# A change to a kernel

A Trainium2 kernel in raw Bass. Each change is traced through the code before it is run; then its result is given, and at the end why.

## The inputs

From the reference program:

~~~python
D_MODEL = 1024
BATCH = 1
SEQ = 256
DEPTH = 2
D_MIX = D_MODEL
D_FF = 2816
NORM_EPS = 1e-6
CONV_W = 4
A_WIDTH = 384
A_HEADS = 6
A_HEAD_DIM = A_WIDTH // A_HEADS
LRU_C = 8.0
B_WIDTH = 384
B_HEADS = 6
B_HEAD_DIM = B_WIDTH // B_HEADS
B_GROUPS = 2
B_STATE = 128
B_CHUNK = 128
B_CONV_DIM = B_WIDTH + 2 * B_GROUPS * B_STATE
B_IN = B_WIDTH + B_CONV_DIM + B_HEADS
C_WIDTH = 256
C_GROUPS = 4
C_GROUP_DIM = C_WIDTH // C_GROUPS
C_CHUNK = 128
IN_COLS = 2 * A_WIDTH + B_IN + 2 * C_WIDTH
DEPTH_2 = 1
SSM_WIDTH = D_MODEL // 2
SSM_GROUP = 16
SSM_GROUPS = SSM_WIDTH // SSM_GROUP
SSM_STATE = 64
DT_MIN = 1e-3
DT_MAX = 1e-1
CONV_CH = D_MODEL // 2
CONV_K = 3
HEAD_DIM = 64
N_HEADS = (D_MODEL // 2) // HEAD_DIM
N_KV_HEADS = 2
GQA = N_HEADS // N_KV_HEADS
ATTN_WIDTH = N_HEADS * HEAD_DIM
KV_WIDTH = N_KV_HEADS * HEAD_DIM
CMP_BLOCK = 32
SEL_BLOCK = 64
N_SELECT = 16
WINDOW = 512
CMP_HIDDEN = 256
Q_CHUNK = 64
FORCE_SCORE = 1e4
NSA_BRANCHES = 3
MIX_BRANCHES = 3
RMS_EPS = 1e-6
def setup_inputs(seed=0):
    out = dict(first_inputs(seed))
    for name, value in second_inputs(seed + 1).items():
        if name != "x":
            out[name + "_2"] = value
    return out
def setup_inputs(seed=0):
    import zlib
    import numpy as np
    out = dict(_drawn_inputs(seed))
    spreads = {}
    factors = {'lru_b_r': 26.412,
     'lru_b_i': 8.0,
     'sgu_ln_g': 3.511,
     'sgu_ln_b': 8.0,
     'mix_norm_g_2': 5.507,
     'ssm_lam_re_2': 200.0,
     'q_norm_g_2': 64.0,
     'k_norm_g_2': 64.0,
     'cmp_pe_2': 49.232,
     'ffn_norm_g_2': 45.578,
     'ssm_lam_im_2': 64.0,
     'ssm_b_re_2': 64.0,
     'ssm_b_im_2': 64.0,
     'ssm_c_re_2': 64.0,
     'ssm_c_im_2': 64.0,
     'ssm_d_2': 4.507,
     'ssm_log_dt_2': 64.0,
     'ssm_w_glu_2': 3.823,
     'cmp_w1_2': 4.454,
     'cmp_w2_2': 4.01}
    for name, (base, spread) in spreads.items():
        noise = np.random.default_rng([zlib.crc32(name.encode()), seed]).standard_normal(out[name].shape)
        drawn = base * np.exp(spread * noise) if base else spread * noise
        out[name] = jnp.asarray(drawn.astype(out[name].dtype))
    for name, factor in factors.items():
        out[name] = (out[name] * factor).astype(out[name].dtype)
    return out
~~~

## The kernel

This version passes the check below. Parts that the changes do not touch are left out, as marked.

~~~python
import concourse.bass as bass
from concourse import mybir
from concourse.alu_op_type import AluOpType as ALU
from contextlib import ExitStack
F32 = mybir.dt.float32
F32R = mybir.dt.float32r
ACT = mybir.ActivationFunctionType
AX = mybir.AxisListType
P = 128
S = 256
T = S // P
D = 1024
# ... lines 13 to 23 left out
HEADS = 6
HD = 64
# ... lines 26 to 45 left out
D_ROUNDS = D_MIXED + 16
D_CONV = [D_ROUNDS + c for c in (0, 1, 2, 4, 5, 6, 7, 9, 10, 11, 12, 14)]
D_B = [D_ROUNDS + c for c in (3, 8, 13, 18)]
E_CHUNK = [D_MIXED + c for c in (2, 5, 8, 11, 12, 13, 14, 15)] + [D_ROUNDS + c for c in (15, 16, 17, 19, 20, 21, 22, 23, 24)]
# ... lines 50 to 73 left out
PN, NPN = columns(("cw", 12), ("ssm_d", 4), ("lre", 16), ("lim", 16), ("ldt", 16), ("c", 1024), ("q_g", HD),
                  ("k_g", 3 * HD), ("pe", 32), ("w2", 4 * HD), ("ffn_g", KD))
class Signal:
# ... lines 77 to 80 left out
    def inc(self, ins):
        ins.then_inc(self.sem, 1)
        self.k += 1
    def wait(self, eng, k):
        eng.wait_ge(self.sem, self.base + k)
# ... lines 86 to 98 left out
BANKED = (["zdt0", "zdt1"] + [f"xbc{b}" for b in XBC_ORDER] + ["rec0", "cs", "rec1", "rec2", "gate0", "xtok0", "xtok1", "csb0", "csb1", "csb2", "gate1"]
          + [f"lru{b}" for b in range(AB)] + ["csb3", "csb4", "csb5", "gate2", "uv0", "uv1", "sgu0", "sgu1"]
          + ["ybt0", "ybt1", "ybt2", "yct0", "yct1"])
JOBS = ["zdt0", "cbt", "cs", "xtok0", "xtok1", "csb0", "csb1", "csb2", "lru0", "lru1", "lru2", "csb3", "csb4", "csb5"]
JOBS += ["uv0"] + [f"y{h}" for h in range(HEADS)] + ["sgu0", "sgu1", "ybt0", "ybt1", "ybt2", "yct0", "yct1"]
JOB = {name: k + 1 for k, name in enumerate(JOBS)}
BANK = {name: k % 4 for k, name in enumerate(BANKED)}
BY_DVE = ["cs", "xtok0", "xtok1"] + [f"csb{h}" for h in range(HEADS)] + ["sgu0", "sgu1"]
BY_ACT = [name for name in BANKED[:BANKED.index("sgu0")] if name not in BY_DVE and name[:3] not in ("rec", "xbc")]
# ... lines 108 to 116 stand in the diff
SCORES, INPUTS, TURNED, CHANNEL = [(len(BANKED2) + k) % 4 for k in range(4)]
SPARE = 4
for _r in range(ROUNDS):
    _turn = [f"pt{_r - 1}"] if _r else []
    _new = [f"sc{_r}", f"bu{_r}"]
    _channel = [f"cv{_r}"] if _r < 12 else [f"e{_r - 4}"]
    _cmp = [["pct"], ["co0", "co1"]] if _r == 0 else [[], []]
# ... lines 124 to 126 left out
    BY_ACT2 += _turn + _new[:1] + _cmp[0] + (_channel if _r >= 12 or _r % 3 == 0 else []) + _cmp[1]
    BY_DVE2 += ([f"bu{_r + 1}"] if _r + 1 < ROUNDS else []) + (_channel if _r < 12 and _r % 3 else [])
# ... lines 129 to 133 left out
BY_ACT2 += _tail
BY_DVE2 += _ots
JOBS2 += ["pt15", "pv15", "y515"] + _ots
_late = []
for _i in range(KD):
    _gates = [f"g{_i}{_b}" for _b in range(3) if (_i, _b) not in EARLY]
    _late += _gates + [f"lin{_i}", f"br{_i}"]
    BY_ACT2 += _gates
    BY_DVE2 += [f"lin{_i}", f"br{_i}"]
BANKED2 += _late
BANK2.update((_name, [TURNED, SCORES, INPUTS, CHANNEL][_k % 4]) for _k, _name in enumerate(_late))
JOB2 = {name: k + 1 for k, name in enumerate(JOBS2)}
def block_program(nc, stream, x_in, pf_a, pf_b, pm, pm2, out):
    ctx = ExitStack()
    with ctx:
# ... lines 149 to 156 left out
        xn = sb("xn", [P, T, D])
# ... lines 158 to 165 left out
        par = sb("par", [P, NPM])
        ident = sb("ident", [P, P])
        upper = sb("upper", [P, S])
        maskadd = sb("maskadd", [P, S])
# ... lines 170 to 179 left out
        def m1(name, shape, dt=F32):
            return scope.enter_context(nc.sbuf_tensor(name, shape, dt))
# ... lines 182 to 205 left out
        dm = m1("dm", [P, 2, 3, 384])
        yb = m1("yb", [P, T, BW])
        yc = m1("yc", [P, T, CW])
        vx = m1("vx", [P, T, CW])
        lnm = m1("lnm", [P, 2, T])
        scope.close()
# ... lines 212 to 228 stand in the diff
        pc = m1("pc", [P, T, 8, 16])
        ce = m1("ce", [P, T, 8, 8])
        cst = m1("cst", [P, 8])
        table = [m1("table", [P, 2, 2, S]), par[:, NPN:NPN + 4 * S].rearrange("p (a b n) -> p a b n", a=2, b=2)]
        frac = m1("frac", [P, 2, S])
        v2, g2 = m1("v2", [P, 2, S]), m1("g2", [P, 2, S])
        rotated = m1("rotated", [P, 2, 2, 2, S])
# ... lines 236 to 238 left out
        mask8 = m1("mask8", [P, 8])
        cmask = m1("cmask", [P, T, 2, 8])
        ngate = m1("ngate", [P, T * 24])
        s5p = m1("s5p", [P, 8, 16])
        qk_ms, qk_rstd = m1("qk_ms", [P, 24]), m1("qk_rstd", [P, 24])
        kc_st = m1("kc_st", [P, 2])
# ... lines 245 to 250 stand in the diff
        xc = v2[:, :, :].rearrange("p w (j n) -> p w j n", j=16)
        hid = g2
        minus_cre = par[:, NPN + 4 * S:NPN + 6 * S]
        sq = sm[:, :, :, :].rearrange("p t b n -> p t (b n)")
        vcs = sm[:, 1, :, :].rearrange("p b (h n) -> p (b h) n", h=4)
        scope.close()
        ohi, olo = sb("ohi", [P, 4, S], F32R), sb("olo", [P, 4, S], F32R)
        gx = sb("gx", [P, 4, S])
        gates32 += [gx[:, j, :] for j in range(3)] + [xn[:, t, 512:768] for t in range(T)]
# ... lines 260 to 335 left out
        vrstd = mixsig("vrstd", T)
        vln = mixsig("vln", T)
        yc_ready = mixsig("yc", T)
        wst = mixsig("wst", 1)
        vstep = mixsig("vstep", VSTEPS)
        def one(name):
            s = Signal(sem("n_" + name), 0)
# ... lines 343 to 352 stand in the diff
        def chunk(tensor, place, c, n=1):
            at = place.slot(c)
            assert at + n <= RING
            return tensor[:, at * CH:(at + n) * CH]
        def used(place, c):
            return slice(0, place.widths.get(c, CH))
        def split_hi(act, place, cs):
            for c in cs:
                cols = used(place, c)
                act.wait_ge(arrived[place.slot(c)], place.loaded(c))
                act.wait_ge(consumed, place.count(c))
                nc.scalar.activation(chunk(whi, place, c)[:, cols], chunk(raw, place, c)[:, cols], ACT.Copy).then_inc(hi_ready, 1)
        def split_lo(dve, place, cs):
            for c in cs:
                cols = used(place, c)
                dve.wait_ge(hi_ready, place.count(c))
                nc.vector.tensor_tensor(chunk(wlo, place, c)[:, cols], chunk(raw, place, c)[:, cols], chunk(whi, place, c)[:, cols].bitcast(F32),
                                        ALU.subtract).then_inc(lo_ready, 1)
        def split_lo_pool(pool, place, cs):
            pool.wait_ge(lo_ready, place.count(cs[0] - 1))
            for c in cs:
                cols = used(place, c)
                pool.wait_ge(hi_ready, place.count(c))
                nc.gpsimd.tensor_tensor(chunk(wlo, place, c)[:, cols], chunk(raw, place, c)[:, cols], chunk(whi, place, c)[:, cols].bitcast(F32),
                                        ALU.subtract).then_inc(lo_ready, 1)
# ... lines 378 to 381 left out
        def bc(ap, n):
            return ap.unsqueeze(2).broadcast_to([P, ap.shape[1], n])
# ... lines 384 to 412 left out
        def high(act, q, g, granules):
            for i in granules:
                act.wait_ge(xt_ready, q * 8 + (i + 1))
                for a in range(2):
                    bank, t, k = granule(i, a)
                    ins = nc.scalar.activation(xhi[:, k, t * P:(t + 1) * P], bank, ACT.Identity, scale=g[:, k:k + 1])
                ins.then_inc(xhi_ready, 1)
        def low(dve, q, g, granules):
            for i in granules:
                dve.wait_ge(xhi_ready, q * 8 + (i + 1))
                for a in range(2):
                    bank, t, k = granule(i, a)
                    ins = nc.vector.scalar_tensor_tensor(out=xlo[:, k, t * P:(t + 1) * P], in0=bank, scalar=g[:, k:k + 1],
                                                         in1=xhi[:, k, t * P:(t + 1) * P].bitcast(F32), op0=ALU.mult, op1=ALU.subtract)
                ins.then_inc(xlo_ready, 1)
# ... lines 428 to 433 left out
        def mean_square(parts, t, out, done, eps):
            nc.vector.scalar_tensor_tensor(out=out[:, t:t + 1], in0=parts[:, 2 * t:2 * t + 1], scalar=eps, in1=parts[:, 2 * t + 1:2 * t + 2],
                                           op0=ALU.add, op1=ALU.add).then_inc(done, 1)
# ... lines 437 to 442 left out
        def weighted(dve, p, t, g, parts):
            for h in parts:
                dve.wait_ge(pss_ready, p * 2 * T + (2 * t + h + 1))
                nc.vector.tensor_tensor(xn[:, t, halves_of(h)], acc[:, t, halves_of(h)], g[:, halves_of(h)], ALU.mult).then_inc(upd_ready, 1)
# ... lines 447 to 461 left out
        def scales(dve, q, t):
            dve.wait_ge(rstd_ready, q * T + (t + 1))
            nc.vector.tensor_scalar(rdiag[:, t, :], ident[:, :], xrstd[:, t:t + 1], None, ALU.mult).then_inc(xn_ready, 1)
# ... lines 465 to 564 left out
        def ffn_pe(pe, n, q, place, turns):
# ... lines 566 to 593 left out
            def down(at, j, c, hidden):
# ... lines 595 to 597 left out
                for t in range(T):
                    for h in range(2):
                        cols = halves_of(h)
# ... lines 601 to 603 left out
            def first_down(at, c, hidden):
# ... lines 605 to 607 left out
                for t in range(T):
                    for h in range(2):
                        cols = halves_of(h)
# ... lines 611 to 645 left out
        def ffn_act(act, n, q, place, following):
# ... lines 647 to 650 left out
            def head_high(t):
                act.wait_ge(ht_ready, n * T + (t + 1))
                nc.scalar.activation(hhi[:, 0:2, t * P:(t + 1) * P], W[t][:, 0:S].rearrange("p (j n) -> p j n", j=2), ACT.Copy).then_inc(hth_ready, 1)
# ... lines 654 to 663 left out
            nc.scalar.activation(rrow[:, :], W[3][:, 0:S], ACT.Copy).then_inc(row_copied, 1)
# ... lines 665 to 677 left out
        def ffn_dve(dve, n, q, place, following):
# ... lines 679 to 682 left out
            def head_low(t):
                dve.wait_ge(hth_ready, n * T + (t + 1))
                nc.vector.tensor_tensor(hlo[:, 0:2, t * P:(t + 1) * P], W[t][:, 0:S].rearrange("p (j n) -> p j n", j=2),
                                        hhi[:, 0:2, t * P:(t + 1) * P].bitcast(F32), ALU.subtract).then_inc(hlo_ready, 1)
            def tile(m, b, j, at, c, split, free=None):
# ... lines 688 to 703 left out
                nc.vector.tensor_tensor(hlo[:, j % 4, :], h32[:, j % 2, :], hhi[:, j % 4, :].bitcast(F32), ALU.subtract).then_inc(hlo_ready, 1)
# ... lines 705 to 729 left out
        def bank(name, cols=slice(0, 512)):
            return W[BANK[name]][:, cols]
        def begin(pe, banked, name):
# ... lines 733 to 738 left out
            elif before[:3] == "xbc":
                xbc_conv.wait(pe, XBC_ORDER.index(int(before[3:])) + 1)
            elif before in BY_ACT:
                evac.wait(pe, BY_ACT.index(before) + 1)
            elif before in BY_DVE:
                vec.wait(pe, BY_DVE.index(before) + 1)
            else:
                y_lo.wait(pe, Y_ORDER.index(before) + 1)
        def mix_pe(pe, q, r, place, turns):
            def done(name, ins):
                job.inc(ins)
                assert job.k == JOB[name], name
# ... lines 751 to 795 left out
            nc.tensor.matmul(bank("cs", slice(0, HEADS)), tri, ad[:, 0, :], start=True, stop=True)
            nc.tensor.matmul(bank("cs", slice(8, 8 + HEADS)), ones, ad[:, 0, :], start=True, stop=False)
            done("cs", nc.tensor.matmul(bank("cs", slice(8, 8 + HEADS)), tri, ad[:, 1, :], start=False, stop=True))
# ... lines 799 to 828 left out
            for h in range(HEADS):
                g = h // 3
                m_ready.wait(pe, g + 1)
                w, cols = dm[:, g, h % 3], slice(h * HD, (h + 1) * HD)
# ... lines 833 to 858 left out
            for i, k in enumerate(OUT_ORDER[:-HELD]):
# ... lines 860 to 866 left out
                for t in range(T):
                    for h in range(2):
                        cols = slice(h * 512, (h + 1) * 512)
# ... lines 870 to 875 left out
        def mix_act(act, place):
            def emptied(name, ins):
                evac.inc(ins)
                assert BY_ACT[evac.k - 1] == name, name
# ... lines 880 to 888 left out
            def decays(g):
                vec.wait(act, BY_DVE.index(f"csb{3 * g + 2}") + 1)
# ... lines 891 to 930 left out
            evac.wait(act, BY_ACT.index(f"lru{AB - 1}") + 1)
# ... lines 932 to 939 left out
            evac.wait(act, BY_ACT.index("gate2") + 1)
# ... lines 941 to 974 left out
        def mix_dve(dve, place):
            def step(ins):
                vstep.inc(ins)
                vstep.wait(dve, vstep.k)
            def conv(out_, bank_, w, b, done):
                step(nc.vector.tensor_scalar(out_, bank_, w[:, 3:4], b, ALU.mult, ALU.add))
                for late in range(1, 4):
                    ins = nc.vector.scalar_tensor_tensor(out=out_[:, late:], in0=bank_[:, 0:S - late], scalar=w[:, 3 - late:4 - late], in1=out_[:, late:],
# ... lines 983 to 989 left out
            def emptied(name, ins):
                vec.inc(ins)
                assert BY_DVE[vec.k - 1] == name, name
# ... lines 993 to 1021 left out
            for t in range(T):
                ins = nc.vector.scalar_tensor_tensor(out=ad[:, t, :], in0=sp_[:, t * HEADS:(t + 1) * HEADS], scalar=-1.0, in1=ea[:, :], op0=ALU.mult, op1=ALU.mult)
# ... lines 1024 to 1032 left out
            job.wait(dve, JOB["cs"])
            emptied("cs", nc.vector.tensor_scalar(ncs[:, :, :], bank("cs", slice(0, 16)).rearrange("p (t h) -> p t h", t=T)[:, :, 0:HEADS], -1.0, None, ALU.mult))
# ... lines 1035 to 1072 left out
            for t in range(T):
                evac.wait(dve, BY_ACT.index(f"uv{t}") + 1)
# ... lines 1075 to 1098 left out
        def bank2(name, cols=slice(0, 512)):
            return W[BANK2[name]][:, cols] if BANK2[name] < SPARE else acc[:, 1, 512:D][:, cols]
        def begin2(pe, name):
            i = BANKED2.index(name)
            before = [other for other in BANKED2[:i] if BANK2[other] == BANK2[name]][-1:]
            if before:
                before = before[0]
                if before in BY_ACT2:
                    evac2.wait(pe, BY_ACT2.index(before) + 1)
                else:
                    vec2.wait(pe, BY_DVE2.index(before) + 1)
        def nkeys(t):
            return (t + 1) * P
        def mix2_pe(pe, q, r, place, turns):
            def done(name, ins):
                job2.inc(ins)
                assert JOBS2[job2.k - 1] == name, (name, JOBS2[job2.k - 1])
# ... lines 1116 to 1143 left out
            done("q0", tokens("q0", 0, D_Q, 512, first=True))
# ... lines 1145 to 1154 left out
            done("kv0", tokens("kv0", 0, D_KV, 512))
# ... lines 1156 to 1158 left out
            def early(*js):
                for j in js:
                    channels(f"e{j}", E_CHUNK[j])
            def compress(w, half):
                if half == 0:
                    begin2(pe, f"hid{w}")
                    xc_ready.wait(pe, w + 1)
# ... lines 1166 to 1172 left out
            for w in range(2):
                for half in range(2):
                    compress(w, half)
                    early(2 * w + half)
            for w in range(2):
                begin2(pe, f"hidt{w}")
                evac2.wait(pe, BY_ACT2.index(f"hid{w}") + 1)
                for b in range(2):
                    m = nc.tensor.transpose(bank2(f"hidt{w}", slice(b * 16, b * 16 + 16)), hid[0:16, w, b * P:(b + 1) * P], ident[0:16, 0:16])
                done(f"hidt{w}", m)
            early(4)
            for w in range(2):
                begin2(pe, f"cmp{w}")
                evac2.wait(pe, BY_ACT2.index(f"hidt{w}") + 1)
                for b in range(2):
                    hidden = hidT[:, b, :] if w == 0 else pcT[:, b, :]
                    m = nc.tensor.matmul(bank2(f"cmp{w}", slice(0, HD))[0:16 if w == 0 else P], hidden, par[:, PN["w2"]][:, (2 * w + b) * HD:(2 * w + b + 1) * HD],
                                         start=b == 0, stop=b == 1)
                done(f"cmp{w}", m)
            early(5)
            qn_ready.wait(pe, T)
            for t in range(T):
                for b in range(2):
                    name = f"qt{t}{b}"
# ... lines 1197 to 1220 stand in the diff
            wc_ready.wait(pe, 1)
            def scores(r):
                h, t = r // 2, r % 2
                begin2(pe, f"sc{r}")
# ... lines 1225 to 1231 stand in the diff
                c = D_B[r // 4]
                begin2(pe, f"bu{r}")
                pe.wait_ge(lo_ready, place.count(c))
                for i in range(2):
                    at = slice((r % 4 * 2 + i) * P, (r % 4 * 2 + i + 1) * P)
                    m = product(bank2(f"bu{r}", slice(i * S, (i + 1) * S)), chunk(whi, place, c)[:, at], chunk(wlo, place, c)[:, at],
                                y5hi[:, r // 4, :], y5lo[:, r // 4, :], True, True)
                if r % 4 == 3:
                    m[-1].then_inc(consumed, 1)
                else:
                    done(f"bu{r}", m[-1])
            def states_out(pair):
                rot_ready.wait(pe, 2 * pair + 2)
                k = pair // 2
                if pair % 2 == 0 and k >= 2:
                    y5sum.wait(pe, k - 1)
                for i in range(4):
                    for r in (2 * pair, 2 * pair + 1):
                        cre, cim = [par[:, PN["c"]][:, (2 * r + j) * 32:(2 * r + j + 1) * 32] for j in range(2)]
                        left = (cre, cim, cim, minus_cre[:, r * 32:(r + 1) * 32])[i]
                        at = 32 * (r % 4)
                        m = nc.tensor.matmul(acc[at:at + 32, 1, k % 2 * S:(k % 2 + 1) * S], left, rotated[:, r % 2, i // 2, i % 2, :], start=i == 0, stop=i == 3)
                done(f"y5{2 * pair + 1}", m)
            def turn(r):
                t = r % 2
                begin2(pe, f"pt{r}")
                evac2.wait(pe, BY_ACT2.index(f"sc{r}") + 1)
                for b in range(2):
                    for k in range(t + 1):
                        m = nc.tensor.transpose(bank2(f"pt{r}", slice((b * 2 + k) * P, (b * 2 + k + 1) * P)), sm[:, r % 2, b, k * P:(k + 1) * P], ident[:, :])
                done(f"pt{r}", m)
            def compressed():
                begin2(pe, "pct")
                pc_ready.wait(pe, T)
                for t in range(T):
                    m = nc.tensor.transpose(bank2("pct", slice(t * P, (t + 1) * P)), pc[:, t, :, :].rearrange("p h n -> p (h n)"), ident[:, :])
                done("pct", m)
            def compressed_values(t):
                begin2(pe, f"co{t}")
                evac2.wait(pe, BY_ACT2.index("pct") + 1)
                vec2.wait(pe, BY_DVE2.index("cmp1") + 1)
                done(f"co{t}", nc.tensor.matmul(bank2(f"co{t}"), pcT[:, t, :], vcs.rearrange("p h n -> p (h n)"), start=True, stop=True))
            def values(r):
                h, t = r // 2, r % 2
                evac2.wait(pe, BY_ACT2.index(f"pt{r}") + 1)
                if r % 4 == 0 and r >= 8:
                    combined.wait(pe, r // 4 - 1)
                for b in range(2):
                    at = r // 4 % 2 * 512 + h % 2 * S + t * P + b * HD
                    for k in range(t + 1):
                        m = nc.tensor.matmul(acc[:, 0, at:at + HD], pT[:, r % 2, (b * 2 + k) * P:(b * 2 + k + 1) * P], xn[:, k, 768 + b * P + (h // 4) * HD:768 + b * P + (h // 4 + 1) * HD],
                                             start=k == 0, stop=k == t)
                done(f"pv{r}", m)
# ... lines 1285 to 1308 left out
            combined.wait(pe, 4)
# ... lines 1310 to 1314 left out
            for i in range(KD):
# ... lines 1316 to 1318 left out
                for name, c, left, right in ((f"lin{i}", LATE[f"lin{i}"], (y5hi, y5lo), (y5hi, y5lo)), (f"br{i}", LATE[f"br{i}"], (cvhi, cvlo), (ohi, olo))):
                    begin2(pe, name)
                    pe.wait_ge(lo_ready, place.count(c))
                    if i == 0:
                        y5_split.wait(pe, 4)
                        cv_split.wait(pe, 4)
                        vec2.wait(pe, BY_DVE2.index("ot3") + 1)
# ... lines 1326 to 1331 left out
            for k in range(KD - HELD):
# ... lines 1333 to 1336 left out
                for t in range(T):
                    for h in range(2):
                        cols = slice(h * 512, (h + 1) * 512)
# ... lines 1340 to 1347 left out
        def mix2_act(act, place):
            def emptied(name, ins):
                evac2.inc(ins)
                assert BY_ACT2[evac2.k - 1] == name, (name, BY_ACT2[evac2.k - 1])
            def projected(c):
                act.wait_ge(consumed, place.count(c) + RING)
            def copy(name, o, i):
                emptied(name, nc.scalar.activation(o, i, ACT.Copy))
            split_hi(act, place, [4, 5])
            def turns(g):
                if g:
                    tab.wait(act, 4 * g - 2)
                for i in range(2):
                    tab_k.inc(nc.scalar.activation(frac[:, i, :], tokens_f[:, :], ACT.Identity, scale=s5p[:, 2, 2 * g + i:2 * g + i + 1], bias=magic[:, 0:1]))
                tab_k.wait(act, 4 * g + 2)
                for i in range(2):
                    tab_k.inc(nc.scalar.activation(frac[:, i, :], frac[:, i, :], ACT.Identity, bias=magic[:, 1:2]))
            def tables(g):
                o = table[g % 2]
                if g == 1:
                    wc_ready.wait(act, 1)
# ... lines 1369 to 1373 left out
                tab.wait(act, 4 * g + 2)
                tab.inc(nc.scalar.activation(o[:, :, 0, :], o[:, :, 0, :], ACT.Square))
                tab.wait(act, 4 * g + 3)
# ... lines 1377 to 1383 left out
            for i in range(4):
                w, h = i // 2, i % 2
                projected(D_KVC + i)
                for p in range(2):
                    rows = slice(p * HD, (p + 1) * HD)
                    src = bank2(f"kvc{i}", slice(0, S))[rows].rearrange("d (b j p) -> d j b p", b=8, p=2)[:, :, :, p]
                    ins = nc.scalar.activation(xc[rows, w, :, h * 8:h * 8 + 8], src, ACT.Copy)
# ... lines 1391 to 1395 left out
            def inputs(b):
                projected(D_U + b)
                copy(f"u{b}", uT[:, b, :], bank2(f"u{b}", slice(0, S)))
                split_hi(act, place, [15 + b])
            act.wait_ge(par_loaded, 3 * 16)
            s5a.inc(nc.scalar.activation(s5p[:, 0, :], par[:, PN["ldt"]], ACT.Exp))
            s5v.wait(act, 2)
            s5a.inc(nc.scalar.activation(s5p[:, 3, :], s5p[:, 1, :], ACT.Exp))
            inputs(0)
            s5v.wait(act, 3)
            s5a.inc(nc.scalar.activation(s5p[:, 4, :], s5p[:, 2, :], ACT.Sin, scale=TWO_PI))
            s5a.inc(nc.scalar.activation(s5p[:, 5, :], s5p[:, 2, :], ACT.Sin, scale=TWO_PI / 2))
# ... lines 1408 to 1411 left out
            for w in range(2):
                xc32.wait(act, w + 1)
                xcs.inc(nc.scalar.activation(xchi[:, w], xc[:, w], ACT.Copy))
            masks.inc(nc.scalar.activation(identr[:, :], ident[:, :], ACT.Copy))
            masks.inc(nc.scalar.activation(maskr[:, :], y5t[:, 0:P], ACT.Copy))
# ... lines 1417 to 1419 left out
            copy("kv0", xn[:, 0, 512:], bank2("kv0"))
            split_hi(act, place, range(18, 21))
            projected(D_KV + 3)
            copy("kv1", xn[:, 1, 512:], bank2("kv1"))
            split_hi(act, place, [21])
            projected(D_U3)
            copy("u3", uT[:, 3, :], bank2("u3", slice(0, S)))
            split_hi(act, place, [22])
            evac2.wait(act, evac2.k)
            for b in range(4):
                ucopy.inc(nc.scalar.activation(y5hi[:, b, :], uT[:, b, :], ACT.Copy))
            def early(*js):
                for j in js:
                    projected(E_CHUNK[j])
                    copy(f"e{j}", gates32[j], bank2(f"e{j}", slice(0, S)))
                    if not 8 <= j < 12:
                        split_hi(act, place, [E_CHUNK[j] + 6])
            for w in range(2):
                split_hi(act, place, [c + 6 for c in W1_CHUNK[4 * w:4 * w + 2]])
                early(2 * w)
                projected(W1_CHUNK[4 * w + 3])
                emptied(f"hid{w}", nc.scalar.activation(hid[0:16, w, :], bank2(f"hid{w}", slice(0, S))[0:16], ACT.Gelu_apprx_tanh))
                split_hi(act, place, [c + 6 for c in W1_CHUNK[4 * w + 2:4 * w + 4]])
                early(2 * w + 1)
            for w in range(2):
                job2.wait(act, JOB2[f"hidt{w}"])
                src = bank2(f"hidt{w}", slice(0, 32)).rearrange("p (b n) -> p b n", b=2)
                if w == 0:
                    copy("hidt0", hidT[:, :, :], src)
                else:
# ... lines 1450 to 1467 stand in the diff
            early(7)
            def turned_back(p):
                job2.wait(act, JOB2[f"pt{p}"])
                if p >= 2:
                    job2.wait(act, JOB2[f"pv{p - 2}"])
                nb = p % 2 + 1
                src = bank2(f"pt{p}").rearrange("p (b n) -> p b n", b=2)[:, :, 0:nb * P]
                dst = pT[:, p % 2, :].rearrange("p (b n) -> p b n", b=2)[:, :, 0:nb * P]
                copy(f"pt{p}", dst, src)
            def s5_gelu(k):
                y5sum.wait(act, k + 1)
                y5g.inc(nc.scalar.activation(y5t[:, :], y5t[:, :], ACT.Gelu_apprx_tanh))
                y5g.wait(act, k + 1)
                y5_hi.inc(nc.scalar.activation(y5hi[:, k, :], y5t[:, :], ACT.Copy))
            for r in range(ROUNDS):
# ... lines 1483 to 1485 left out
                smax.wait(act, r + 1)
                for b in range(2):
                    ins = nc.scalar.activation(sm[:, t, b, 0:nkeys(t)], bank2(f"sc{r}", slice(b * S, b * S + nkeys(t))), ACT.Exp,
                                               bias=nm[:, t, b:b + 1], accum_out=rs[:, r // 4 % 2, h % 2, t, b:b + 1])
                emptied(f"sc{r}", ins)
                if 3 <= r <= 12 and r % 3 == 0:
                    vec2.wait(act, BY_DVE2.index(f"cv{r - 1}") + 1)
                    cv_hi.inc(nc.scalar.activation(cvhi[:, r // 3 - 1, :], cvt[:, :], ACT.Copy))
                if r == 0:
                    job2.wait(act, JOB2["pct"])
                    copy("pct", pcT[:, :, :].rearrange("p t n -> p (t n)"), bank2("pct", slice(0, S)))
# ... lines 1497 to 1500 left out
                if r >= 12:
                    early(r - 4)
                elif r % 3 == 0:
# ... lines 1504 to 1506 left out
                    copy(f"cv{r}", cc[:, :], bank2(f"cv{r}", slice(0, S)))
                if r == 0:
                    for i in range(T):
                        job2.wait(act, JOB2[f"co{i}"])
                        copy(f"co{i}", otok[:, i, :], bank2(f"co{i}"))
# ... lines 1512 to 1515 left out
            early(12, 13)
            s5_gelu(3)
            early(14, 15, 16)
            for b in range(4):
                job2.wait(act, JOB2[f"ot{b}"])
                o_hi.inc(nc.scalar.activation(ohi[:, b, :], bank2(f"ot{b}", slice(0, S)), ACT.Copy))
# ... lines 1522 to 1545 left out
        def mix2_pool(pool):
# ... lines 1547 to 1549 left out
            s5m.wait(pool, 1)
            mean_pow(rstds[:, :, 0:8], means[:, :, 0:8], 8)
            s5m.wait(pool, 2)
            mean_pow(rstds[:, :, 8:12], means[:, :, 8:12], 4)
            coef_ready.wait(pool, 1)
            def step(ins):
                pool_step.inc(ins)
                pool_step.wait(pool, pool_step.k)
# ... lines 1558 to 1567 left out
            s5m.wait(pool, 3)
            nrm.inc(nc.gpsimd.tensor_tensor(kc_st[0:16, 1:2], kc_st[0:16, 0:1], halves[0:16, 0:1], ALU.pow))
            step(tt(cim, b3, d3, ALU.add))
            step(tt(d3, a3, small[:, 0:1].unsqueeze(2).broadcast_to([P, 16, 32]), ALU.mult))
            step(tt(d3, d3, d3, ALU.add))
            wc_ready.inc(nc.gpsimd.tensor_copy(cre, a3))
            for r in range(ROUNDS):
                cosr, sinr = [table[r // 2 % 2][:, r % 2, i, :].unsqueeze(1).broadcast_to([P, 2, S]) for i in range(2)]
# ... lines 1576 to 1578 left out
                tt(rotated[:, r % 2, 1, :, :], g2[:, :, :], sinr, ALU.mult)
                rot_ready.inc(tt(rotated[:, r % 2, 0, :, :], g2[:, :, :], cosr, ALU.mult))
        def mix2_dve(dve, place):
            def step(ins):
                vstep2.inc(ins)
                vstep2.wait(dve, vstep2.k)
            def emptied(name, ins):
                vec2.inc(ins)
                assert BY_DVE2[vec2.k - 1] == name, (name, BY_DVE2[vec2.k - 1])
            tt, ts, stt = nc.vector.tensor_tensor, nc.vector.tensor_scalar, nc.vector.scalar_tensor_tensor
# ... lines 1589 to 1591 left out
            def fraction(g):
                for i in range(2):
                    tab_k.wait(dve, 4 * g + 4)
                    step(stt(out=frac[:, i, :], in0=tokens_f[:, :], scalar=s5p[:, 2, 2 * g + i:2 * g + i + 1], in1=frac[:, i, :], op0=ALU.mult, op1=ALU.subtract))
                frac_ready.inc(ts(frac[:, :, :], frac[:, :, :], 0.5, -0.5, ALU.min, ALU.max))
            means = qk_ms[:, :].rearrange("p (t n) -> p t n", t=T)
            def squared(t, cols, heads, at):
                n = cols.stop - cols.start
                step(tt(sq[:, t, 0:n], xn[:, t, cols], xn[:, t, cols], ALU.mult))
                step(nc.vector.tensor_reduce(qk_ms[:, t * 12 + at:t * 12 + at + heads], sq[:, t, 0:n].rearrange("p (h n) -> p h n", h=heads), AX.X, ALU.add))
            def mean(cols):
                s5m.inc(ts(means[:, :, cols], means[:, :, cols], 1.0 / HD, EPS, ALU.mult, ALU.add))
            for t in range(T):
                evac2.wait(dve, BY_ACT2.index(f"q{t}") + 1)
# ... lines 1606 to 1610 left out
            s5a.wait(dve, 1)
            s5v.inc(tt(sp(6), par[:, PN["lim"]], sp(0), ALU.mult))
            s5v.inc(tt(sp(1), par[:, PN["lre"]], sp(0), ALU.mult))
            s5v.wait(dve, 2)
            step(ts(sp(7), sp(6), 1.0 / TWO_PI_EXACT, MAGIC, ALU.mult, ALU.add))
            step(ts(sp(7), sp(7), MAGIC, None, ALU.subtract))
            for part in TWO_PI_PARTS:
                step(stt(out=sp(6), in0=sp(7), scalar=-part, in1=sp(6), op0=ALU.mult, op1=ALU.add))
            step(ts(sp(2), sp(6), 1.0 / TWO_PI_EXACT, 0.5, ALU.mult, ALU.min))
            s5v.inc(ts(sp(2), sp(2), -0.5, None, ALU.max))
            split_lo(dve, place, [15])
# ... lines 1622 to 1629 stand in the diff
                xc32.inc(tt(xc[:, w], xc[:, w], bc(par[:, PN["pe"]][:, w * 16:(w + 1) * 16], 16), ALU.add))
            dve.wait_ge(consts2, 8)
            fraction(0)
            split_lo(dve, place, [17])
            for w in range(2):
                xcs.wait(dve, w + 1)
                xc_ready.inc(tt(xclo[:, w], xc[:, w], xchi[:, w].bitcast(F32), ALU.subtract))
            evac2.wait(dve, BY_ACT2.index("kv0") + 1)
# ... lines 1638 to 1640 left out
            evac2.wait(dve, BY_ACT2.index("kv1") + 1)
# ... lines 1642 to 1644 left out
            for b in range(4):
                ucopy.wait(dve, b + 1)
                uhl_ready.inc(tt(y5lo[:, b, :], uT[:, b, :], y5hi[:, b, :].bitcast(F32), ALU.subtract))
            split_lo(dve, place, range(23, 26))
            nrm.wait(dve, 2)
            for t in range(T):
                k3 = xn[:, t, 512:768].rearrange("p (h n) -> p h n", h=4)
# ... lines 1652 to 1658 stand in the diff
                        qn_ready.inc(ins)
            split_lo(dve, place, range(26, 29))
            split_lo(dve, place, [29, 30])
            s5a.wait(dve, 4)
            step(tt(sp(5), sp(5), sp(5), ALU.mult))
            step(ts(sp(5), sp(5), -2.0, 1.0, ALU.mult, ALU.add))
            step(tt(sp(5), sp(5), sp(3), ALU.mult))
            step(ts(sp(5), sp(5), 1.0, None, ALU.subtract))
            step(tt(sp(4), sp(4), sp(3), ALU.mult))
            step(tt(sp(6), par[:, PN["lre"]], par[:, PN["lre"]], ALU.mult))
            step(tt(sp(7), par[:, PN["lim"]], par[:, PN["lim"]], ALU.mult))
            step(tt(sp(6), sp(6), sp(7), ALU.add))
            step(nc.vector.reciprocal(sp(6), sp(6)))
            step(tt(sp(7), sp(5), par[:, PN["lre"]], ALU.mult))
            split_lo(dve, place, [31])
            step(tt(sp(0), sp(4), par[:, PN["lim"]], ALU.mult))
            step(tt(sp(7), sp(7), sp(0), ALU.add))
            step(tt(sp(7), sp(7), sp(6), ALU.mult))
            step(tt(sp(0), sp(4), par[:, PN["lre"]], ALU.mult))
            step(tt(sp(1), sp(5), par[:, PN["lim"]], ALU.mult))
            step(tt(sp(0), sp(0), sp(1), ALU.subtract))
            step(tt(sp(0), sp(0), sp(6), ALU.mult))
            step(ts(sp(5), sp(0), -1.0, None, ALU.mult))
# ... lines 1682 to 1695 stand in the diff
                m3 = cmask[:, t, 0, :].unsqueeze(1).broadcast_to([P, 8, 8])
                o3 = cmask[:, t, 1, :].unsqueeze(1).broadcast_to([P, 8, 8])
                emptied(f"cs{t}", tt(c3, bank2(f"cs{t}", slice(0, 64)).rearrange("p (h n) -> p h n", h=8), m3, ALU.add))
                vec2.wait(dve, vec2.k)
                step(nc.vector.tensor_reduce(cst[:, 0:8], c3, AX.X, ALU.max))
                csm.inc(tt(c3, c3, bc(cst[:, 0:8], 8), ALU.subtract))
                cexp.wait(dve, t + 1)
# ... lines 1703 to 1707 left out
                step(tt(pc[:, t, 0:4, 0:8], c3[:, 0:4, :], bc(cst[:, 0:4], 8), ALU.mult))
                pc_ready.inc(tt(pc[:, t, 4:8, 8:16], c3[:, 4:8, :], bc(cst[:, 4:8], 8), ALU.mult))
            def s5_sum(k):
                job2.wait(dve, JOB2[f"y5{4 * k + 3}"])
                y5sum.inc(stt(out=y5t[:, :], in0=uT[:, k, :], scalar=par[:, PN["ssm_d"]][:, k:k + 1], in1=acc[:, 1, k % 2 * S:(k % 2 + 1) * S], op0=ALU.mult, op1=ALU.add))
            def s5_low(k):
                y5_hi.wait(dve, k + 1)
                y5_split.inc(tt(y5lo[:, k, :], y5t[:, :], y5hi[:, k, :].bitcast(F32), ALU.subtract))
            def combine(j):
                job2.wait(dve, JOB2[f"pv{4 * j + 3}"])
                evac2.wait(dve, BY_ACT2.index(f"sc{4 * j + 3}") + 1)
# ... lines 1719 to 1722 left out
                step(tt(sg[:, :, :].rearrange("p h (c n) -> p (h c) n", n=HD), acc[:, 0, j % 2 * 512:(j % 2 + 1) * 512].rearrange("p (c n) -> p c n", n=HD),
                        bc(scale.rearrange("p h t b -> p (h t b)"), HD), ALU.mult))
                four = sg[:, :, :].rearrange("p h (t b n) -> p h t b n", t=T, b=2)
                step(tt(four[:, :, :, 0, :], four[:, :, :, 0, :], four[:, :, :, 1, :], ALU.add))
                o = otok[:, :, 2 * j * HD:2 * (j + 1) * HD].rearrange("p t (h n) -> p h t n", h=2)
                if j == 0:
                    evac2.wait(dve, BY_ACT2.index("co1") + 1)
                combined.inc(tt(o, o, four[:, :, :, 0, :], ALU.add))
                combined.wait(dve, j + 1)
            split_lo(dve, place, [E_CHUNK[7] + 6])
            def front(r):
                h, t = r // 2, r % 2
                nk = nkeys(t)
                job2.wait(dve, JOB2[f"sc{r}"])
                if r >= 2:
                    evac2.wait(dve, BY_ACT2.index(f"sc{r - 2}") + 1)
                smax.inc(nc.vector.tensor_reduce(nm[:, t, :], bank2(f"sc{r}").rearrange("p (b n) -> p b n", b=2)[:, :, 0:nk], AX.X, ALU.max, negate=True))
                tab.wait(dve, 4 * h + 4)
                cosr, sinr = [table[h % 2][:, t, i, :].unsqueeze(1).broadcast_to([P, 2, S]) for i in range(2)]
# ... lines 1742 to 1747 left out
                emptied(f"bu{r}", tt(h32[:, :, :], b3, sinr, ALU.mult))
            front(0)
            for r in range(ROUNDS):
                vec2.wait(dve, BY_DVE2.index(f"bu{r}") + 1)
# ... lines 1752 to 1765 left out
                if r < 12:
                    j = r // 3
                    if r % 3 == 1:
                        dve.wait_ge(consumed, place.count(D_CONV[r]) + RING)
                        evac2.wait(dve, BY_ACT2.index(f"cv{r - 1}") + 1)
                        emptied(f"cv{r}", tt(zpad[:, 2:], bank2(f"cv{r}", slice(0, S)), cc[:, :], ALU.mult))
                        vec2.wait(dve, vec2.k)
# ... lines 1773 to 1791 left out
            for b in range(4):
                o_hi.wait(dve, b + 1)
                ins = tt(olo[:, b, :], bank2(f"ot{b}", slice(0, S)), ohi[:, b, :].bitcast(F32), ALU.subtract)
# ... lines 1795 to 1799 left out
            for i in range(KD):
# ... lines 1801 to 1806 left out
                if late:
                    evac2.wait(dve, BY_ACT2.index(f"g{i}2") + 1)
# ... lines 1809 to 1811 left out
                vec2.wait(dve, vec2.k)
# ... lines 1813 to 1816 left out
                vec2.wait(dve, vec2.k)
# ... lines 1818 to 1849 left out
        def _(pool):
            nc.gpsimd.memset(ident[:, :], 0.0).then_inc(pads, 1)
            nc.gpsimd.memset(upper[:, :], 1.0).then_inc(pads, 1)
            nc.gpsimd.memset(maskadd[:, :], 0.0).then_inc(pads, 1)
            nc.gpsimd.memset(lnm[:, :, :], 0.0).then_inc(pads, 1)
            pool.wait_ge(pads, 4)
            nc.gpsimd.affine_select(out=ident[:, :], in_=ident[:, :], compare_op=ALU.not_equal, fill=1.0, base=0, pattern=[[-1, P]], channel_multiplier=1).then_inc(consts, 1)
            nc.gpsimd.affine_select(out=upper[:, :], in_=upper[:, :], compare_op=ALU.is_ge, fill=0.0, base=0, pattern=[[1, S]], channel_multiplier=-1).then_inc(consts, 1)
            nc.gpsimd.affine_select(out=maskadd[:, :], in_=maskadd[:, :], compare_op=ALU.is_ge, fill=NEG, base=0, pattern=[[1, S]], channel_multiplier=-1).then_inc(consts, 1)
# ... lines 1859 to 1896 left out
            nc.gpsimd.memset(pc[:, :, :, :], 0.0).then_inc(consts2, 1)
# ... lines 1898 to 2129 left out
~~~

## The check

Each version is built for the chip and then run in the instruction-level simulator with its race detector on. The run must end, and the outputs must be finite and agree with the reference within bounds. A version can fail by a data race, a semaphore race, a deadlock, NaN or inf, wrong values, a read of memory that it has not written, or a refusal by the build. The simulator fills memory that was never written with NaN and refuses most reads of bytes that still belong to an earlier tile.

## Change 1, to the kernel above

~~~diff
--- before.py
+++ after.py
@@ -108,9 +108,9 @@
 Y_ORDER = ["ya", "ybt0", "ybt1", "ybt2", "yct0", "yct1"]
 ROUNDS = 16
 BANKED2 = (["q0", "q1"] + [f"kvc{i}" for i in range(4)] + ["ng", "u0", "u1", "u2", "kv0", "kv1", "u3", "hid0", "e0", "e1", "hid1", "e2",
-           "e3", "hidt0", "hidt1", "e4", "cmp0", "cmp1", "e5", "qt00", "qt01", "qt10", "qt11", "kt0", "kt1", "kct", "e6", "cs0", "cs1", "e7"])
+           "e3", "hidt0", "hidt1", "e4", "cmp0", "cmp1", "e5", "qt00", "qt01", "qt10", "qt11", "kt0", "kt1", "e6", "kct", "cs0", "cs1", "e7"])
 BANK2 = {name: k % 4 for k, name in enumerate(BANKED2)}
-BY_DVE2 = ["cmp1", "cs0", "cs1", "bu0"]
+BY_DVE2 = ["cmp1", "qt00", "qt01", "qt10", "qt11", "kt0", "kt1", "kct", "cs0", "cs1", "bu0"]
 BY_ACT2 = BANKED2[:BANKED2.index("hid0")] + ["e0", "hid0", "e1", "e2", "hid1"]
 BY_ACT2 += [name for name in BANKED2[BANKED2.index("e3"):] if name not in BY_DVE2]
 JOBS2 = ["q0", "kv0"] + [name for name in BANKED2[BANKED2.index("hidt0"):] if name[0] != "e"]
@@ -212,17 +212,17 @@
         y5hi, y5lo = sb("y5hi", [P, 4, S], F32R), sb("y5lo", [P, 4, S], F32R)
         cvhi, cvlo = sb("cvhi", [P, 4, S], F32R), sb("cvlo", [P, 4, S], F32R)
         scope = ExitStack()
-        qT = m1("qT", [HD, 8, S])
-        kT = m1("kT", [HD, 4, S])
+        qT = m1("qT", [P, 8, S], F32R)
+        kT = m1("kT", [P, 4, S], F32R)
         blocks_scope = ExitStack()
         xchi, xclo = [blocks_scope.enter_context(nc.sbuf_tensor(name, [P, 2, 16, 16], F32R)) for name in ("xchi", "xclo")]
         blocks_scope.close()
         otok = m1("otok", [P, T, 512])
         hidT = m1("hidT", [P, 2, 16])
-        kcn = m1("kcn", [16, HD])
-        kcT = m1("kcT", [HD, 16])
+        kcn = m1("kcn", [16, 2, HD])
+        kcT, kclo = m1("kcT", [P, 16], F32R), m1("kclo", [HD, 16], F32R)
         zpad = m1("zpad", [P, S + 2])
-        cc, cvt = m1("cc", [P, S]), m1("cvt", [P, S])
+        cc, cvt = maskadd, upper
         sm = m1("sm", [P, 2, 2, S])
         pT = m1("pT", [P, 2, 512])
         pcT = m1("pcT", [P, T, P])
@@ -245,6 +245,8 @@
         halves = m1("halves", [P, 24])
         magic = m1("magic", [P, 2])
         nm, rs = m1("nm", [P, 2, 2]), m1("rs", [P, 2, 2, 2, 2])
+        klo = m1("klo", [HD, 4, S], F32R)
+        qd = rotated[:, :, :, :, :].rearrange("p t a b n -> p t (a b n)")
         uT = u32
         gates32 = [pfb[:, j * S:(j + 1) * S] for j in range(4)] + [pfa[:, j * S:(j + 1) * S] for j in range(4)]
         gates32 += [xn[:, t, j * S:(j + 1) * S] for t in range(T) for j in range(2)]
@@ -343,10 +345,10 @@
             s.begin(0)
             return s
         job2, evac2, vec2 = one("job"), one("evac"), one("vec")
-        (s5a, s5v, s5m, nrm, ucopy, uhl_ready, xc32, xcs, xc_ready, qn_ready, kcn_ready, wc_ready, csm, cexp, pc_ready, tab_k, tab,
+        (qk_hi, s5a, s5v, s5m, nrm, ucopy, uhl_ready, xc32, xcs, xc_ready, qn_ready, kcn_ready, wc_ready, csm, cexp, pc_ready, tab_k, tab,
          frac_ready, smax, combined, masks, rot_ready, y5sum, y5g, y5_hi, y5_split, scanned, coef_ready, pool_step, early_gate, cz, cv_hi, cv_split, o_hi, sgl_ready,
          mix32, mix_hi, mix_lo, vstep2) = [one(n) for n in (
-             "s5a s5v s5m nrm ucopy uhl xc32 xcs xc qn kcn wc csm cexp pc tabk tab frac smax combined masks rot y5sum y5g y5hi y5split "
+             "qkhi s5a s5v s5m nrm ucopy uhl xc32 xcs xc qn kcn wc csm cexp pc tabk tab frac smax combined masks rot y5sum y5g y5hi y5split "
              "scanned coef poolstep egate cz cvhi cvsplit ohi sgl mix32 mixhi mixlo vstep2").split()]
         consts2 = sem("consts2")
         block = ctx.enter_context(nc.Block())
@@ -1197,24 +1199,26 @@
                     begin2(pe, name)
                     for a in range(4):
                         h = 4 * b + a
-                        m = nc.tensor.transpose(bank2(name, slice(a * P, (a + 1) * P))[0:HD], xn[:, t, h * HD:(h + 1) * HD], ident[:, :])
+                        m = nc.tensor.transpose(bank2(name, slice(a * P, (a + 1) * P)), qd[:, t, h * P:(h + 1) * P], ident[:, :])
                     done(name, m)
             qn_ready.wait(pe, 2 * T)
             for t in range(T):
                 name = f"kt{t}"
                 begin2(pe, name)
                 for a in range(4):
-                    m = nc.tensor.transpose(bank2(name, slice(a * P, (a + 1) * P))[0:HD], xn[:, t, 512 + a * HD:512 + (a + 1) * HD], ident[:, :])
+                    m = nc.tensor.transpose(bank2(name, slice(a * P, (a + 1) * P)), xn[:, t, a * P:(a + 1) * P], ident[:, :])
                 done(name, m)
+            early(6)
             begin2(pe, "kct")
             kcn_ready.wait(pe, 1)
-            done("kct", nc.tensor.transpose(bank2("kct", slice(0, 16))[0:HD], kcn[0:16, :], ident[0:16, 0:16]))
-            early(6)
-            evac2.wait(pe, BY_ACT2.index("kct") + 1)
+            done("kct", nc.tensor.transpose(bank2("kct", slice(0, 16)), kcn[0:16, :, :].rearrange("p i n -> p (i n)"), ident[0:16, 0:16]))
+            vec2.wait(pe, BY_DVE2.index("kct") + 1)
             for t in range(T):
                 begin2(pe, f"cs{t}")
                 for h in range(8):
-                    m = nc.tensor.matmul(bank2(f"cs{t}", slice(h * 8, h * 8 + 8)), qT[:, h, t * P:(t + 1) * P], kcT[:, (h // 4) * 8:(h // 4) * 8 + 8], start=True, stop=True)
+                    cols = slice((h // 4) * 8, (h // 4) * 8 + 8)
+                    nc.tensor.matmul(bank2(f"cs{t}", slice(h * 8, h * 8 + 8)), qT[:, h, t * P:(t + 1) * P], kcT[:, cols], start=True, stop=False)
+                    m = nc.tensor.matmul(bank2(f"cs{t}", slice(h * 8, h * 8 + 8)), qT[0:HD, h, t * P:(t + 1) * P], kclo[:, cols], start=False, stop=True)
                 done(f"cs{t}", m)
             early(7)
             uhl_ready.wait(pe, 4)
@@ -1225,7 +1229,9 @@
                 if r == 0:
                     masks.wait(pe, 2)
                 for b in range(2):
-                    nc.tensor.matmul(bank2(f"sc{r}", slice(b * S, b * S + nkeys(t))), qT[:, h, t * P:(t + 1) * P], kT[:, 2 * b + h // 4, 0:nkeys(t)], start=True, stop=False)
+                    o = bank2(f"sc{r}", slice(b * S, b * S + nkeys(t)))
+                    nc.tensor.matmul(o, qT[:, h, t * P:(t + 1) * P], kT[:, 2 * b + h // 4, 0:nkeys(t)], start=True, stop=False)
+                    nc.tensor.matmul(o, qT[0:HD, h, t * P:(t + 1) * P], klo[:, 2 * b + h // 4, 0:nkeys(t)], start=False, stop=False)
                     m = nc.tensor.matmul(bank2(f"sc{r}", slice(b * S + t * P, b * S + (t + 1) * P)), identr[:, :], maskr[:, :], start=False, stop=True)
                 done(f"sc{r}", m)
             def states_in(r):
@@ -1450,18 +1456,18 @@
                     copy("hidt1", pcT[:, :, :].rearrange("p b (h n) -> p b h n", h=8), src.unsqueeze(2).broadcast_to([P, 2, 8, 16]))
             early(4)
             job2.wait(act, JOB2["cmp0"])
-            copy("cmp0", kcn[0:16, :], bank2("cmp0", slice(0, HD))[0:16])
+            copy("cmp0", kcn[0:16, 0, :], bank2("cmp0", slice(0, HD))[0:16])
             early(5)
             for t in range(T):
                 for b in range(2):
                     job2.wait(act, JOB2[f"qt{t}{b}"])
-                    copy(f"qt{t}{b}", qT[:, 4 * b:4 * b + 4, t * P:(t + 1) * P], bank2(f"qt{t}{b}")[0:HD].rearrange("p (a n) -> p a n", a=4))
+                    qk_hi.inc(nc.scalar.activation(qT[:, 4 * b:4 * b + 4, t * P:(t + 1) * P], bank2(f"qt{t}{b}").rearrange("p (a n) -> p a n", a=4), ACT.Copy))
             for t in range(T):
                 job2.wait(act, JOB2[f"kt{t}"])
-                copy(f"kt{t}", kT[:, :, t * P:(t + 1) * P], bank2(f"kt{t}")[0:HD].rearrange("p (a n) -> p a n", a=4))
+                qk_hi.inc(nc.scalar.activation(kT[:, :, t * P:(t + 1) * P], bank2(f"kt{t}").rearrange("p (a n) -> p a n", a=4), ACT.Copy))
+            early(6)
             job2.wait(act, JOB2["kct"])
-            copy("kct", kcT[:, :], bank2("kct", slice(0, 16))[0:HD])
-            early(6)
+            qk_hi.inc(nc.scalar.activation(kcT[:, :], bank2("kct", slice(0, 16)), ACT.Copy))
             for t in range(T):
                 csm.wait(act, t + 1)
                 cexp.inc(nc.scalar.activation(ce[:, t], ce[:, t], ACT.Exp))
@@ -1622,8 +1628,8 @@
             nrm.wait(dve, 1)
             for t in range(T):
                 q3 = xn[:, t, 0:512].rearrange("p (h n) -> p h n", h=8)
-                step(tt(q3, q3, bc(qk_rstd[:, t * 12:t * 12 + 8], HD), ALU.mult))
-                qn_ready.inc(stt(out=q3, in0=q3, scalar=HD ** -0.5, in1=par[:, PN["q_g"]].unsqueeze(1).broadcast_to([P, 8, HD]), op0=ALU.mult, op1=ALU.mult))
+                step(stt(out=q3, in0=q3, scalar=HD ** -0.5, in1=par[:, PN["q_g"]].unsqueeze(1).broadcast_to([P, 8, HD]), op0=ALU.mult, op1=ALU.mult))
+                qn_ready.inc(tt(qd[:, t, :].rearrange("p (h i n) -> p h i n", h=8, i=2), q3.unsqueeze(2).broadcast_to([P, 8, 2, HD]), bc(qk_rstd[:, t * 12:t * 12 + 8], P).rearrange("p h (i n) -> p h i n", i=2), ALU.mult))
             split_lo(dve, place, [16])
             for w in range(2):
                 evac2.wait(dve, BY_ACT2.index(f"kvc{2 * w + 1}") + 1)
@@ -1652,7 +1658,8 @@
                 step(tt(k3, k3, bc(qk_rstd[:, t * 12 + 8:t * 12 + 12], HD), ALU.mult))
                 for b in range(2):
                     kb = k3[:, 2 * b:2 * b + 2, :]
-                    ins = tt(kb, kb, par[:, PN["k_g"]][:, (b + 1) * HD:(b + 2) * HD].unsqueeze(1).broadcast_to([P, 2, HD]), ALU.mult)
+                    ins = tt(xn[:, t, b * S:(b + 1) * S].rearrange("p (h i n) -> p h i n", h=2, i=2), kb.unsqueeze(2).broadcast_to([P, 2, 2, HD]),
+                             par[:, PN["k_g"]][:, (b + 1) * HD:(b + 2) * HD].unsqueeze(1).unsqueeze(1).broadcast_to([P, 2, 2, HD]), ALU.mult)
                     if b == 0:
                         step(ins)
                     else:
@@ -1682,14 +1689,30 @@
             coef_ready.inc(ts(sp(1), sp(7), -1.0, None, ALU.mult))
             split_lo(dve, place, range(32, E_CHUNK[4] + 7))
             evac2.wait(dve, BY_ACT2.index("cmp0") + 1)
-            step(tt(sq[0:16, 0, 0:HD], kcn[0:16, :], kcn[0:16, :], ALU.mult))
+            step(tt(sq[0:16, 0, 0:HD], kcn[0:16, 0, :], kcn[0:16, 0, :], ALU.mult))
             step(nc.vector.tensor_reduce(kc_st[0:16, 0:1], sq[0:16, 0, 0:HD], AX.X, ALU.add))
             s5m.inc(ts(kc_st[0:16, 0:1], kc_st[0:16, 0:1], 1.0 / HD, EPS, ALU.mult, ALU.add))
             nrm.wait(dve, 3)
             job2.wait(dve, JOB2["cmp1"])
             emptied("cmp1", tt(vcs, bank2("cmp1", slice(0, HD)).unsqueeze(1).broadcast_to([P, 8, HD]), bc(mask8[:, :], HD), ALU.mult))
-            kcn_ready.inc(stt(out=kcn[0:16, :], in0=kcn[0:16, :], scalar=kc_st[0:16, 1:2], in1=par[0:16, PN["k_g"]][:, 0:HD], op0=ALU.mult, op1=ALU.mult))
-            split_lo(dve, place, range(E_CHUNK[5] + 6, E_CHUNK[6] + 7))
+            for i in (1, 0):
+                ins = stt(out=kcn[0:16, i, :], in0=kcn[0:16, 0, :], scalar=kc_st[0:16, 1:2], in1=par[0:16, PN["k_g"]][:, 0:HD], op0=ALU.mult, op1=ALU.mult)
+                if i:
+                    step(ins)
+                else:
+                    kcn_ready.inc(ins)
+            split_lo(dve, place, [E_CHUNK[5] + 6])
+            for i, (t, b) in enumerate((t, b) for t in range(T) for b in range(2)):
+                qk_hi.wait(dve, i + 1)
+                o = qT[HD:P, 4 * b:4 * b + 4, t * P:(t + 1) * P]
+                emptied(f"qt{t}{b}", tt(o, bank2(f"qt{t}{b}")[HD:P].rearrange("p (a n) -> p a n", a=4), o.bitcast(F32), ALU.subtract))
+            for t in range(T):
+                qk_hi.wait(dve, 2 * T + t + 1)
+                cols = slice(t * P, (t + 1) * P)
+                emptied(f"kt{t}", tt(klo[:, :, cols], bank2(f"kt{t}")[0:HD].rearrange("p (a n) -> p a n", a=4), kT[0:HD, :, cols].bitcast(F32), ALU.subtract))
+            split_lo(dve, place, [E_CHUNK[6] + 6])
+            qk_hi.wait(dve, 3 * T + 1)
+            emptied("kct", tt(kclo[:, :], bank2("kct", slice(0, 16))[0:HD], kcT[0:HD, :].bitcast(F32), ALU.subtract))
             for t in range(T):
                 job2.wait(dve, JOB2[f"cs{t}"])
                 c3 = ce[:, t]
~~~

### Trace

1. The diff, in order:
- `BANKED2`: `e6` moves ahead of `kct`. `BY_DVE2` gains the four `qt`, two `kt` and `kct`.
- `qT` and `kT` become 128 partitions of F32R. `kcn` is doubled, `kcT` is widened, and `kclo` is new.
- `cc, cvt` become `maskadd, upper`.
- `klo` is new, and `qd` is a view of `rotated`.
- Signal `qk_hi` is new.
- PE transposes 128-wide duplicated rows. The `cs` and `sc` matmuls gain a low term.
- ACT copies now increment `qk_hi`.
- DVE writes `qd`, duplicated k into `xn[:, t, 0:512]` and both halves of `kcn`, then subtracts to form the low parts.

2. Bank numbers. Counting `BANKED2` from 0: `cmp1` 23, `e5` 24, `qt00` 25, `qt01` 26, `qt10` 27, `qt11` 28, `kt0` 29, `kt1` 30, `e6` 31, `kct` 32, `cs0` 33, `cs1` 34, `e7` 35. Modulo 4, `e6` takes bank 3 after `qt10`, `kct` bank 0 after `qt11`, `cs0` bank 1 after `kt0`, `cs1` bank 2 after `kt1`, and `e7` bank 3 after `e6`. The length stays 36, so `SCORES` stays 0.

3. Do the evacuation lists match the code?
- `BY_ACT2` from `e3` is now `e3, hidt0, hidt1, e4, cmp0, e5, e6, e7`. ACT runs `cmp0`, `early(5)`, `early(6)`, `early(7)`; its `qt`, `kt` and `kct` copies no longer call `emptied`.
- DVE runs `cmp1`, four `qt`, two `kt`, `kct`, `cs0`, `cs1`, as listed.
- `JOBS2` drops the `e` names and keeps `kt1, kct, cs0`, which is the PE order. The assertions hold.

4. `qk_hi` values: `qt` gives 1 to 4, `kt` gives 5 and 6, `kct` gives 7. DVE waits for `i + 1` = 1..4, then `2 * T + t + 1` = 5, 6, then `3 * T + 1` = 7. One engine increments it, so each value has one meaning.

5. Can ACT and DVE meet in a bank, or PE overwrite it early? DVE reads `qt00` only after `qk_hi` 1, which is attached to ACT's own read. PE reuses bank 1 for `kt0` only after `vec2` of `qt00`. The DVE increment implies that both readers are done. For `kct`, PE waits on `vec2` of `qt11`. No bank conflict.

6. Is there a cycle?
- DVE produces `kcn_ready` before any new `qk_hi` wait. Its split of `E_CHUNK[5] + 6` needs ACT's `early(5)`, which needs PE's `early(5)`, ahead of the `qt` transposes.
- ACT then waits for the `qt` jobs. PE needs `vec2` of `cmp1` for `qt10`, already given, and `vec2` of `qt00` and `qt01` for the `kt` tiles, given from `qk_hi` 1 and 2.
- PE's `early(6)` needs `qt10` emptied. DVE's split of `E_CHUNK[6] + 6` needs ACT's `early(6)`, which needs only PE's `e6`.
- PE's `kct` needs `qt11` emptied and `kcn_ready`. ACT gives 7 and DVE finishes. The two DVE splits equal the removed `range(E_CHUNK[5] + 6, E_CHUNK[6] + 7)`, two chunks.
The chain runs through.

7. Low and high arithmetic. PE transposes `qd` columns `h*128..`, holding q twice. ACT rounds all 128 rows into `qT`, and DVE replaces rows 64..127 by PSUM minus rounded. `kT` holds rounded k in both halves. The 128-row product is qhi·khi + qlo·khi, and `qT[0:HD]` with `klo` adds qhi·klo. The missing qlo·klo is second order. `kcT` and `kclo` do the same for `cs`. In `cs` each head closes before the next `start=True`, so clearing the bank's bits harms nothing; the Trainium skill's PSUM page says only bits are cleared, not data. In `sc` only the first matmul of each b starts, and b=0 is complete before b=1.

8. Shapes. `rotated` per t is 2·2·256 = 1024 = 8·128. The output `[P, 8, 2, 64]`, `q3.unsqueeze(2)` and the zero-step `bc(...)` split into `i n` agree, with three free dims, as in `four[:, :, :, 0, :]`. The k write covers `b*256 + h*128 + i*64 + n`, so a = 2b + h, the index that `scores` uses. The half-partition operands of DVE's `qt` subtract both start at 64. Each new subtract has one PSUM input.

9. Does the k write destroy q in `xn[:, t, 0:512]` too soon? PE now reads `qd`. The only q readers are DVE's own earlier instructions, with several `step` waits on that engine between. Gates `e8` to `e11` write there only in rounds 12 to 15, after the `kt` jobs.

10. `qd` against Pool's `rotated`. Pool writes it per round behind the scanned states; the exact waits are in left-out lines. `bu0` comes in PE order after every `qt` transpose, and states derived from it carry that order. Could Pool's coefficient scratch `a3, b3, d3` sit in `rotated`? Its definition is left out; ACT's `wc_ready.wait(act, 1)` before `table[1]`, a piece of `par`, points to `par`. Nothing printed shows a clash.

11. `kcn`: i=1 reads half 0 and writes half 1 with a `step`. Then i=0 updates half 0 in place and increments `kcn_ready`. Both halves are scaled once. ACT's `cmp0` wrote half 0 first.

12. `cc, cvt = maskadd, upper`. Are the masks read after `cv0` writes `cc`? The score mask is `maskr`, copied by ACT from `y5t` before the rounds on the same queue. `upper` and `maskadd` serve the first mixer, and the second mixer's signals are made once with base 0, so it runs once. Other readers would be in left-out lines; none is printed in the rounds.

13. Overlays. `qT` stays 8 KiB and `kT` 4 KiB per partition, so `ohi`, `olo` and `gx` fall on the same bytes. `e12` to `e14`, in `gx`, come after the rounds. `xchi, xclo` (4 KiB) lie on `otok` (4 KiB) exactly. Growth is 4096 + 256 + 64 bytes less 2048 for `cc, cvt`, about 2.3 KiB; the total cannot be formed.

14. Readiness for `scores`: PE waited for `vec2` of `kct`, which follows all `qT`, `kT`, `klo` and `kclo` writes in DVE order, each gated by ACT's matching `qk_hi`. The removed `evac2` wait on `kct` is covered by it.

15. Weighing. No printed line yields a fault. The riskiest new access is `qT` written by ACT and half-rewritten by DVE, closed by `qk_hi` and `vec2` of `kct`. The remaining doubts are space, the mask aliases and the early use of `rotated`. The forecast is a pass.

Verdict before the run: it passes the check (chance of passing: 80 in 100).

### Result

The version passed the check. It also gave the right result on a Trainium2 chip.

## Why change 1 passed

A near version read memory that it had not written, or went out of bounds:

~~~text
RuntimeError: Attempt to read data for sbuf tensor xchi (id: 68) accessed memory that's potentially conflicting with
  - otok (line 181, 
~~~

From that version to this one:

~~~diff
--- before.py
+++ after.py
@@ -1207,5 +1207,5 @@
                 begin2(pe, name)
                 for a in range(4):
-                    m = nc.tensor.transpose(bank2(name, slice(a * P, (a + 1) * P)), otok[:, t, a * P:(a + 1) * P], ident[:, :])
+                    m = nc.tensor.transpose(bank2(name, slice(a * P, (a + 1) * P)), xn[:, t, a * P:(a + 1) * P], ident[:, :])
                 done(name, m)
             early(6)
@@ -1659,5 +1659,5 @@
                 for b in range(2):
                     kb = k3[:, 2 * b:2 * b + 2, :]
-                    ins = tt(otok[:, t, b * S:(b + 1) * S].rearrange("p (h i n) -> p h i n", h=2, i=2), kb.unsqueeze(2).broadcast_to([P, 2, 2, HD]),
+                    ins = tt(xn[:, t, b * S:(b + 1) * S].rearrange("p (h i n) -> p h i n", h=2, i=2), kb.unsqueeze(2).broadcast_to([P, 2, 2, HD]),
                              par[:, PN["k_g"]][:, (b + 1) * HD:(b + 2) * HD].unsqueeze(1).unsqueeze(1).broadcast_to([P, 2, 2, HD]), ALU.mult)
                     if b == 0:
~~~

The most fragile place is where the duplicated, normalised k is stored. It needs 512 columns per t while the compressed-key blocks are still in use.

`xchi` and `xclo` are 2 × 16 × 16 × 4 = 2048 bytes each per partition. `blocks_scope.close()` frees them, and `otok`, 2 × 512 × 4 = 4096 bytes, takes the same bytes. DVE normalises k after `xc_ready` and the `nrm` wait for 2. No printed wait there shows that PE's `compress` has finished.

The near version wrote k into `otok[:, t, b * S:(b + 1) * S]`. The message names a read of `xchi` that conflicts with `otok`; the reader is likely a `hid` matmul of `compress`, whose lines are left out.

This version writes `xn[:, t, b * S:(b + 1) * S]`, which holds q. Those columns are dead by then: the q hunk puts the finished q into `qd`, and PE transposes `qd[:, t, h * P:(h + 1) * P]`. The printed q readers are earlier DVE instructions, with `step` waits between. PE reads k from `xn` after `qn_ready.wait(pe, 2 * T)`, value 4. The printed first `otok` write is then the `co0` copy in round 0, after all `hid` work in PE order.

The rule that the simulator refuses most reads of freed bytes under the old name while the new tensor is the last to have written them comes from the message and from the text of the check; the overlap comes from the code.

The trace in hindsight. The forecast was right. Step 9 decided it: q in `xn` is dead because PE reads `qd`. Step 13 recounted the `otok` overlay correctly at 4 KiB but did not ask when `otok` is first written.

Step 6 has one false statement: "which needs only PE's `e6`". `early(6)` also runs `split_hi`, which waits on `arrived[place.slot(c)]` and `consumed`, and it stands behind ACT's `kt1` and earlier copies. The chain still runs through.

Step 10 rested on left-out lines and a guess about Pool's scratch; step 12 on left-out readers of the masks; step 13 on a space total that could not be formed. The pass settles the space and shows no clash there in the simulator; the chip run gave the right result.

To carry over. When a change moves an intermediate into a buffer that shares bytes with a closed scope, check that the old tensor's last reader on every engine is ordered before the first new write. When it reuses a live tensor's columns instead, check that every reader of the old data has moved or finished.
